# Weight hi/lo split reworked around an accumulating DMA, with new buffer counts for the feed-forward weight pool

A Trainium2 kernel in Tile, reviewed for correctness before it was run.

## The reference

~~~python
import jax, jax.numpy as jnp
from jax import lax
import numpy as np
D_MODEL = 1024
BATCH = 1
SEQ = 512
DEPTH = 1
N_META = 16
CONV_WIDTH = D_MODEL
CONV_KERNEL = 31
RWKV_HEAD = 64
RWKV_HEADS = D_MODEL // RWKV_HEAD
RWKV_WIDTH = RWKV_HEADS * RWKV_HEAD
DECAY_LORA = 64
ICLR_LORA = 64
GATE_LORA = 160
D_FF = 2816
FFN_KERNEL = 3
ALPHA = (2.0 * DEPTH) ** 0.25
BETA = (8.0 * DEPTH) ** -0.25
LN_EPS = 1e-5
GN_EPS = 64e-5
N_RWKV_COLS = 3 * RWKV_WIDTH + DECAY_LORA + ICLR_LORA + GATE_LORA
N_IN = 2 * CONV_WIDTH + N_RWKV_COLS + 2 * D_MODEL
kernel_name = "hybrid_conformer_rwkv7_gated_deepnorm"
def layer_norm(x, g, b, eps=LN_EPS):
    xf = x.astype(jnp.float32)
    mu = jnp.mean(xf, axis=-1, keepdims=True)
    xc = xf - mu
    var = jnp.mean(xc * xc, axis=-1, keepdims=True)
    y = xc * lax.rsqrt(var + eps) * g.astype(jnp.float32) + b.astype(jnp.float32)
    return y.astype(x.dtype)
def causal_dwconv(x, w):
    k, c = w.shape
    return lax.conv_general_dilated(
        x, w[:, None, :].astype(x.dtype), window_strides=(1,), padding=[(k - 1, 0)],
        dimension_numbers=("NWC", "WIO", "NWC"), feature_group_count=c)
def token_shift(p):
    return jnp.pad(p, ((0, 0), (1, 0), (0, 0)))[:, :-1]
def rwkv7_recurrence(r, decay, k, v, a, b):
    bsz, _, h, n = r.shape
    def step(s, inp):
        r_t, w_t, k_t, v_t, a_t, b_t = inp
        sa = jnp.einsum("bhvk,bhk->bhv", s, a_t)
        s = s * w_t[:, :, None, :] + sa[..., None] * b_t[:, :, None, :] + v_t[..., None] * k_t[:, :, None, :]
        y = jnp.einsum("bhvk,bhk->bhv", s, r_t)
        return s, y
    xs = tuple(jnp.moveaxis(z, 1, 0) for z in (r, decay, k, v, a, b))
    s0 = jnp.zeros((bsz, h, n, n), jnp.float32)
    _, ys = lax.scan(step, s0, xs)
    return jnp.moveaxis(ys, 0, 1)
def rwkv7_time_mix(p, mu, w0, w_decay_up, a0, a_up, g_up, k_k, k_a, r_k, lnx_g, lnx_b, w_out):
    bsz, t, _ = p.shape
    h, n, wd = RWKV_HEADS, RWKV_HEAD, RWKV_WIDTH
    p = p + (token_shift(p) - p) * mu
    i1, i2, i3 = wd, 2 * wd, 3 * wd
    i4, i5 = i3 + DECAY_LORA, i3 + DECAY_LORA + ICLR_LORA
    r, k, v = p[..., :i1], p[..., i1:i2], p[..., i2:i3]
    xw, xa, xg = p[..., i3:i4], p[..., i4:i5], p[..., i5:]
    w = -jax.nn.softplus(-(w0 + jnp.tanh(xw) @ w_decay_up)) - 0.5
    a = jax.nn.sigmoid(a0 + xa @ a_up)
    g = jax.nn.sigmoid(xg) @ g_up
    heads = lambda z: z.reshape(bsz, t, h, n).astype(jnp.float32)
    kk = heads(k * k_k)
    kk = kk / jnp.maximum(jnp.sqrt(jnp.sum(kk * kk, axis=-1, keepdims=True)), 1e-12)
    k = k * (1.0 + (a - 1.0) * k_a)
    decay = jnp.exp(-jnp.exp(heads(w)))
    rh, kh, vh, ah = heads(r), heads(k), heads(v), heads(a)
    o = rwkv7_recurrence(rh, decay, kh, vh, -kk, kk * ah)
    o = layer_norm(o, lnx_g.reshape(h, n), lnx_b.reshape(h, n), GN_EPS)
    o = o + jnp.sum(rh * kh * r_k.astype(jnp.float32), axis=-1, keepdims=True) * vh
    o = o.reshape(bsz, t, wd).astype(p.dtype) * g
    return o @ w_out
def conformer_conv(p, conv_dw, conv_dw_b, conv_ln_g, conv_ln_b, w_conv_out):
    c = p[..., :CONV_WIDTH] * jax.nn.sigmoid(p[..., CONV_WIDTH:])
    c = causal_dwconv(c, conv_dw) + conv_dw_b
    c = jax.nn.silu(layer_norm(c, conv_ln_g, conv_ln_b))
    return c @ w_conv_out
def conv_gated_mlp(h, ffn_up, ffn_dw, ffn_down):
    u = causal_dwconv(h @ ffn_up, ffn_dw)
    return (jax.nn.silu(u[..., D_FF:]) * u[..., :D_FF]) @ ffn_down
def setup_inputs(seed: int = 0) -> dict:
    key = jax.random.key(seed)
    ks = iter(jax.random.split(key, 40))
    L, D = DEPTH, D_MODEL
    def nrm(shape, scale):
        return scale * jax.random.normal(next(ks), shape, jnp.float32)
    def gain(shape):
        return 1.0 + nrm(shape, 0.02)
    def unif(shape, lo, hi):
        return jax.random.uniform(next(ks), shape, jnp.float32, minval=lo, maxval=hi)
    return {
        "x": nrm((BATCH, SEQ, D), 1.0),
        "meta_tokens": nrm((N_META, D), 1.0),
        "ln_in_g": gain((D,)),
        "ln_in_b": nrm((D,), 0.02),
        "w_in": nrm((L, D, N_IN), D ** -0.5),
        "b_gate": nrm((L, 2 * D), 0.02),
        "conv_dw": nrm((L, CONV_KERNEL, CONV_WIDTH), CONV_KERNEL ** -0.5),
        "conv_dw_b": nrm((L, CONV_WIDTH), 0.02),
        "conv_ln_g": gain((L, CONV_WIDTH)),
        "conv_ln_b": nrm((L, CONV_WIDTH), 0.02),
        "w_conv_out": nrm((L, CONV_WIDTH, D), CONV_WIDTH ** -0.5),
        "rwkv_mu": unif((L, N_RWKV_COLS), 0.1, 0.9),
        "w0": unif((L, RWKV_WIDTH), -6.5, -1.5),
        "w_decay_up": nrm((L, DECAY_LORA, RWKV_WIDTH), 0.1 * DECAY_LORA ** -0.5),
        "a0": nrm((L, RWKV_WIDTH), 0.1),
        "a_up": nrm((L, ICLR_LORA, RWKV_WIDTH), 0.1 * ICLR_LORA ** -0.5),
        "g_up": nrm((L, GATE_LORA, RWKV_WIDTH), GATE_LORA ** -0.5),
        "k_k": 0.85 + nrm((L, RWKV_WIDTH), 0.02),
        "k_a": gain((L, RWKV_WIDTH)),
        "r_k": -0.04 + nrm((L, RWKV_HEADS, RWKV_HEAD), 0.02),
        "lnx_g": gain((L, RWKV_WIDTH)),
        "lnx_b": nrm((L, RWKV_WIDTH), 0.02),
        "w_rwkv_out": nrm((L, RWKV_WIDTH, D), RWKV_WIDTH ** -0.5),
        "w_o": nrm((L, D, D), BETA * D ** -0.5),
        "ln1_g": gain((L, D)),
        "ln1_b": nrm((L, D), 0.02),
        "ffn_up": nrm((L, D, 2 * D_FF), D ** -0.5),
        "ffn_dw": nrm((L, FFN_KERNEL, 2 * D_FF), FFN_KERNEL ** -0.5),
        "ffn_down": nrm((L, D_FF, D), BETA * D_FF ** -0.5),
        "ln2_g": gain((L, D)),
        "ln2_b": nrm((L, D), 0.02),
    }
def reference(x, meta_tokens, ln_in_g, ln_in_b, w_in, b_gate, conv_dw, conv_dw_b, conv_ln_g,
              conv_ln_b, w_conv_out, rwkv_mu, w0, w_decay_up, a0, a_up, g_up, k_k, k_a, r_k,
              lnx_g, lnx_b, w_rwkv_out, w_o, ln1_g, ln1_b, ffn_up, ffn_dw, ffn_down, ln2_g, ln2_b):
    bsz = x.shape[0]
    meta = jnp.broadcast_to(meta_tokens[None].astype(x.dtype), (bsz, N_META, D_MODEL))
    h = layer_norm(jnp.concatenate([meta, x], axis=1), ln_in_g, ln_in_b)
    c_end = 2 * CONV_WIDTH
    r_end = c_end + N_RWKV_COLS
    for l in range(DEPTH):
        p = h @ w_in[l]
        y_conv = conformer_conv(p[..., :c_end], conv_dw[l], conv_dw_b[l], conv_ln_g[l],
                                conv_ln_b[l], w_conv_out[l])
        y_rwkv = rwkv7_time_mix(p[..., c_end:r_end], rwkv_mu[l], w0[l], w_decay_up[l], a0[l],
                                a_up[l], g_up[l], k_k[l], k_a[l], r_k[l], lnx_g[l], lnx_b[l],
                                w_rwkv_out[l])
        gates = jax.nn.sigmoid(p[..., r_end:] + b_gate[l])
        y = gates[..., :D_MODEL] * y_conv + gates[..., D_MODEL:] * y_rwkv
        h = layer_norm(ALPHA * h + y @ w_o[l], ln1_g[l], ln1_b[l])
        h = layer_norm(ALPHA * h + conv_gated_mlp(h, ffn_up[l], ffn_dw[l], ffn_down[l]),
                       ln2_g[l], ln2_b[l])
    return h[:, N_META:]
_first_inputs = setup_inputs
def setup_inputs(seed=0):
    import zlib
    import numpy as np
    out = dict(_first_inputs(seed))
    spreads = {}
    factors = {'ln_in_b': 2.74,
     'b_gate': 8.0,
     'conv_dw_b': 8.0,
     'conv_ln_g': 8.0,
     'conv_ln_b': 8.0,
     'w_decay_up': 8.0,
     'a0': 8.0,
     'a_up': 8.0,
     'k_k': 8.0,
     'k_a': 8.0,
     'r_k': 8.0,
     'lnx_g': 8.0,
     'lnx_b': 8.0,
     'ln1_g': 2.737,
     'ln1_b': 2.693,
     'ln2_g': 2.933,
     'ln2_b': 2.769}
    for name, (base, spread) in spreads.items():
        noise = np.random.default_rng([zlib.crc32(name.encode()), seed]).standard_normal(out[name].shape)
        drawn = base * np.exp(spread * noise) if base else spread * noise
        out[name] = __import__('jax').numpy.asarray(drawn.astype(out[name].dtype))
    for name, factor in factors.items():
        out[name] = (out[name] * factor).astype(out[name].dtype)
    return out
_narrow_inputs = setup_inputs
def setup_inputs(seed=0):
    out = dict(_narrow_inputs(seed))
    wider = {'conv_ln_g': 3.93,
     'conv_ln_b': 3.71,
     'k_k': 6.05,
     'k_a': 3.91,
     'lnx_g': 5.37,
     'lnx_b': 5.09,
     'ln2_g': 3.28,
     'ln2_b': 3.3}
    for name, times in wider.items():
        mean = out[name].mean()
        out[name] = (mean + times * (out[name] - mean)).astype(out[name].dtype)
    return out
_drawn_inputs = setup_inputs
def setup_inputs(seed=0):
    import zlib
    import numpy as np
    out = dict(_drawn_inputs(seed))
    spreads = {}
    factors = {}
    for name, (base, spread) in spreads.items():
        noise = np.random.default_rng([zlib.crc32(name.encode()), seed]).standard_normal(out[name].shape)
        drawn = base * np.exp(spread * noise) if base else spread * noise
        out[name] = __import__('jax').numpy.asarray(drawn.astype(out[name].dtype))
    for name, factor in factors.items():
        out[name] = (out[name] * factor).astype(out[name].dtype)
    return out
~~~

## The kernel before

This version passed the check below.

Parts that the change does not touch are left out, as marked.

~~~python
from contextlib import ExitStack, nullcontext
from itertools import chain as chain_
import numpy as np
import concourse.bass as bass
import concourse.tile as tile
from concourse import mybir
from concourse.masks import make_identity
from concourse._compat import with_exitstack
F32 = mybir.dt.float32
F32R = mybir.dt.float32r
AF = mybir.ActivationFunctionType
ALU = mybir.AluOpType
PSUM = bass.MemoryType.PSUM
DRAM = bass.MemoryType.DRAM
P = 128
D = 1024
NK = D // P
SEQ = 512
NMETA = 16
T = SEQ + NMETA
HD = 64
NH = 16
NCH = 9
OFF = 64 - NMETA
DFF = 2816
NF = DFF // P
KC = 31
Q0 = 14
NQ = T - Q0
HALF = ((0, 272), (272, 528))
QH = ((14, 272), (272, 528))
C_RW = 2048
C_R, C_K, C_V = C_RW, C_RW + 1024, C_RW + 2048
C_LORA = C_RW + 3072
C_GA = C_LORA + 288
C_GB = C_GA + 1024
ALPHA = 2.0 ** 0.25
LN_EPS = 1e-5
GN_EPS = 64e-5
EXPM05 = float(np.exp(-0.5))
BACK = 3000
NKEEP = 6
GW = 132
SCHEDULE = ("G0 K0 P0 T0 G1 S01 K1 P1 C0 K2 F0 G2 S12 K3 P2 C1 G3 F1 K4 S23 G4 P3 C2 F2 A S34 K5 P4 C3 F3 G5 S4 A "
            "T5 K6 P5 G6 C4 F4 S56 P6 C5 K7 F5 G7 S67 A A A P7 C6 F6 S7 A A C7 A A N A A A A A A A F7")
@with_exitstack
def hybrid_block(ctx: ExitStack, tc: tile.TileContext, a, out, dbg=None):
    nc = tc.nc
    V, S, G, TE = nc.vector, nc.scalar, nc.gpsimd, nc.tensor
# ... lines 50 to 52 left out
    def pool(stack, name, side, **kw):
        return stack.enter_context(tc.tile_pool(name=name, bufs=1, side=side, reuse_waits="tile", **kw))
    front = tc.high_priority
    def back():
        return tc.high_priority(offset=-BACK)
    def behind(ins, first, why):
        tc.add_manual_dep(ins.ins, first.ins.name, mybir.DependencyInfo(mybir.DependencyClass.NoSync,
                                                                mybir.DependencyReason.DATA), reason=why)
    cp = pool(ctx, "const", "left")
    dr = ctx.enter_context(tc.tile_pool(name="scratch", bufs=1, space=DRAM))
    ctx_w, ctx_h, ctx_ps = ExitStack(), ExitStack(), ExitStack()
    wp = pool(ctx_w, "weights", "left")
    hp = pool(ctx_h, "hpool", "left")
    psp = pool(ctx_ps, "ps", "left", space=PSUM)
    def bank(tag, bufs):
        return psp.tile([P, 512], F32, name="ps_" + tag, tag=tag, bufs=bufs)
    gbank = lambda: bank("g", 3)
    xbank = lambda: bank("x", 2)
    abank = lambda: bank("a", 2)
    mbank = lambda: bank("m", 1)
    ident = cp.tile([P, P], F32, name="ident")
    make_identity(nc, ident)
    eps_ln = cp.tile([P, 1], F32, name="eps_ln")
    G.memset(eps_ln, LN_EPS)
    eps_gn = cp.tile([P, 1], F32, name="eps_gn")
    G.memset(eps_gn, GN_EPS)
    ones_d = cp.tile([P, P], F32, name="ones_d")
    G.memset(ones_d, 1.0 / D)
    bones = cp.tile([P, P], F32, name="bones")
    G.memset(bones, 0.0)
    G.memset(bones[0:64, 0:64], 1.0)
    G.memset(bones[64:128, 64:128], 1.0)
    e2 = cp.tile([P, 2], F32, name="e2")
    G.memset(e2, 0.0)
    G.memset(e2[0:64, 0:1], 1.0)
    G.memset(e2[64:128, 1:2], 1.0)
    cmask = cp.tile([P, P], F32, name="cmask")
    G.memset(cmask, 1.0)
    for r0 in (0, 64):
        G.affine_select(out=cmask[r0:r0 + 64, 0:64], in_=cmask[r0:r0 + 64, 0:64], pattern=[[1, 64]],
                        compare_op=ALU.is_gt, fill=0.0, base=0, channel_multiplier=-1)
        G.affine_select(out=cmask[r0:r0 + 64, 64:128], in_=cmask[r0:r0 + 64, 64:128], pattern=[[1, 64]],
                        compare_op=ALU.is_ge, fill=0.0, base=0, channel_multiplier=-1)
    smask = cp.tile([P, NCH, 65], F32, name="smask")
    G.memset(smask, 1.0)
    G.memset(smask[:, :, 0:1], 0.0)
    w0_init = cp.tile([32, 16], F32, name="w0_init")
    V.tensor_tensor(out=w0_init, in0=ident[0:32, 0:16], in1=ident[0:32, 16:32], op=ALU.add)
    prm = cp.tile([P, 128 + 27 + 31 * 8 + 3 * 44], F32, name="prm")
    names = ["w0", "a0", "k_k", "k_a", "r_k", "lnx_g", "lnx_b", "conv_dw_b",
             "conv_ln_g", "conv_ln_b", "ln1_g", "ln1_b"]
    col = {n: 43 + 8 * i for i, n in enumerate(names)}
    C_MU, C_BG, C_CW, C_FW = 16, 139, 155, 155 + 248
    hhi = hp.tile([P, NK, T], F32R, name="hhi")
    hlo = hp.tile([P, NK, T], F32R, name="hlo")
    def pcol(c, j=0, n=1):
        return prm[:, c + j:c + j + n]
    def par(name, j):
        return prm[:, col[name] + j:col[name] + j + 1]
    def split(dst_hi, dst_lo, src, hi_engine="s"):
        if hi_engine == "s":
            S.copy(out=dst_hi, in_=src)
        else:
            V.tensor_copy(out=dst_hi, in_=src)
        V.tensor_tensor(out=dst_lo, in0=src, in1=dst_hi.bitcast(F32), op=ALU.subtract)
    def wsplit(raw_ap, shape, wpool, after=None, bufs=2):
        wpool = wpool or wp
        with nullcontext() if after is not None else front():
            raw = wp.tile(shape, F32, name="wr", tag="wr", bufs=2)
            load = nc.sync.dma_start(out=raw, in_=raw_ap)
            if after is not None:
                behind(load, after, "weights behind the input")
            hi = wpool.tile(shape, F32R, name="wh", tag="wh", bufs=bufs)
            lo = wpool.tile(shape, F32R, name="wl", tag="wl", bufs=bufs)
            split(hi, lo, raw)
        return hi, lo
    def wload(dram, c0, wpool=None, after=None, bufs=2):
        return wsplit(dram[:, c0:c0 + P].rearrange("(k p) n -> p k n", p=P), [P, NK, P], wpool, after, bufs)
    def gemm(ps, w, xh, xl, sl, nk=NK):
        wh, wl = w
        for k in range(nk):
            TE.matmul(ps, wh[:, k, :], xh(k, sl), start=(k == 0), stop=False)
            TE.matmul(ps, wl[:, k, :], xh(k, sl), start=False, stop=False)
            TE.matmul(ps, wh[:, k, :], xl(k, sl), start=False, stop=(k == nk - 1))
    hh = lambda k, sl: hhi[:, k, sl]
    hl = lambda k, sl: hlo[:, k, sl]
    w_in = a["w_in"][0]
    drv = cp.tile([P, 8 * 7 + 27 + 248 + 16 + 120], F32, name="drv")
    D_NKK, D_HKK, D_HKA, D_FKA, D_HW0, D_HA0 = (8 * i for i in range(6))
    D_OMU, D_HCW, D_HBG, D_SCW = 56, 83, 331, 347
    def dcol(c, j=0, n=1):
        return drv[:, c + j:c + j + n]
    def derive(dst, src, n, mul, add=0.0):
        V.tensor_scalar(out=drv[:, dst:dst + n], in0=prm[:, src:src + n], scalar1=mul, scalar2=add,
                        op0=ALU.mult, op1=ALU.add)
    ctx_a1, ctx_a2 = ExitStack(), ExitStack()
    sp = pool(ctx_a2, "scan", "left")
    c_dr = dr.tile([NK, P, NQ], F32, name="c_dr")
    o_dr = dr.tile([NK, P, NQ], F32, name="o_dr")
    g_dr = dr.tile([2 * NK, P, NQ], F32, name="g_dr")
    ya_dr = dr.tile([NK, P, NQ], F32, name="ya_dr")
    def shifted_half(dst, off, w, mi, hf, rows=P):
        t0, t1 = HALF[hf]
        if hf == 0:
            G.memset(dst[:, 0:off + 1], 0.0)
        pt = gbank()
        n = t1 - t0
        gemm(pt[:, :n], w, hh, hl, slice(t0, t1))
        m = n if t1 < T else n - 1
        with front():
            S.activation(out=dst[:rows, off + t0 + 1:off + t0 + 1 + m], in_=pt[:rows, :m], func=AF.Copy,
                         scale=prm[:rows, C_MU + mi:C_MU + mi + 1])
            V.scalar_tensor_tensor(out=dst[:rows, off + t0:off + t1], in0=pt[:rows, :n],
                                   scalar=drv[:rows, D_OMU + mi:D_OMU + mi + 1],
                                   in1=dst[:rows, off + t0:off + t1], op0=ALU.mult, op1=ALU.add)
    def shifted_gemm(dst, off, w, mi, rows=P):
        for hf in range(2):
            shifted_half(dst, off, w, mi, hf, rows)
    lwp = sp.tile([P, T], F32R, name="lwp")
    lap = sp.tile([P, T], F32R, name="lap")
    lg0h = sp.tile([P, T], F32R, name="lg0h")
    lg0l = sp.tile([P, T], F32R, name="lg0l")
    lg1p = sp.tile([96, T], F32R, name="lg1p")
    ctx_l = ExitStack()
    lp = pool(ctx_l, "lora", "right")
    lx = lp.tile([P, T], F32, name="lx")
    lg0 = lp.tile([P, T], F32, name="lg0")
    lg1 = lp.tile([32, T], F32, name="lg1")
    with tc.tile_pool(name="start", bufs=1, side="right", reuse_waits="tile") as st:
        prow = [st.tile([P, P], F32, name=f"prow{i}") for i in range(6)]
        with front():
            xt = []
            for i in range(5):
                n = NMETA if i == 0 else P
                x_t = st.tile([P, D], F32, name=f"x_t{i}")
                src = a["meta_tokens"] if i == 0 else a["x"][0, (i - 1) * P:i * P, :]
                xdma = nc.sync.dma_start(out=x_t[:n], in_=src)
                xt.append((x_t, n))
            vec = lambda n: (a[n] if len(a[n].shape) == 1 else a[n][0]).rearrange("(r p) -> r p", p=P)
            mu = a["rwkv_mu"][0]
            nc.scalar.dma_start(out=prow[0][0:8, :], in_=vec("ln_in_g"))
            nc.scalar.dma_start(out=prow[0][8:16, :], in_=vec("ln_in_b"))
            nc.scalar.dma_start(out=prow[0][16:42, :], in_=mu[0:3328].rearrange("(r p) -> r p", p=P))
            nc.scalar.dma_start(out=prow[0][42:43, 0:32], in_=mu[3328:3360].rearrange("(r p) -> r p", p=32))
            nc.scalar.dma_start(out=prow[0][42:43, 32:128], in_=mu[3232:3328].rearrange("(r p) -> r p", p=96))
        for i, n in enumerate(names):
            src = a[n][0].rearrange("(r q) n -> r (q n)", q=2) if n == "r_k" else vec(n)
            G.dma_start(out=prow[1][8 * i:8 * i + 8, :], in_=src)
        G.dma_start(out=prow[1][96:112, :], in_=vec("b_gate"))
        cw = a["conv_dw"][0].rearrange("j (c p) -> (j c) p", p=P)
        G.dma_start(out=prow[2], in_=cw[0:128])
        G.dma_start(out=prow[3][0:120, :], in_=cw[128:248])
        fw = a["ffn_dw"][0].rearrange("j (c p) -> (j c) p", p=P)
        G.dma_start(out=prow[4][0:88, :], in_=fw[0:88])
        G.dma_start(out=prow[5][0:44, :], in_=fw[88:132])
        def load_params(i, c0, n):
            pt = mbank()
            TE.transpose(pt[:, 0:n], prow[i][0:n, :], ident[0:n, 0:n])
            V.tensor_copy(out=prm[:, c0:c0 + n], in_=pt[:, 0:n])
        def norm(x_t, n):
            stt = st.tile([P, 2, 6], F32, name="stt", bufs=5)
            for i in range(2):
                V.bn_stats(out=stt[:n, i, :], in_=x_t[:n, 512 * i:512 * i + 512])
            mv = st.tile([P, 2], F32, name="mv", bufs=5)
            V.bn_aggr(out=mv[:n], in_=stt[:n])
            rs = st.tile([P, 1], F32, name="rs", bufs=5)
# ... lines 219 to 222 left out
        def to_channels(hf):
            t0, t1 = HALF[hf]
            for c in range(NK):
                pt = gbank()
                cols = 0
                for x_t, n in xt[0:3] if hf == 0 else xt[3:5]:
                    TE.transpose(pt[:, cols:cols + n], x_t[0:n, c * P:(c + 1) * P], ident[0:n, 0:n])
                    cols += n
                hf_t = st.tile([P, 272], F32, name="hf_t", bufs=3)
                S.activation(out=hf_t[:, :cols], in_=pt[:, :cols], func=AF.Identity,
                             scale=prm[:, c:c + 1], bias=prm[:, 8 + c:9 + c])
                split(hhi[:, c, t0:t1], hlo[:, c, t0:t1], hf_t[:, :cols], "v")
        with front():
            for x_t, n in xt[0:3]:
# ... lines 237 to 242 left out
        lora = ((lx, P), (lg0, P), (lg1, 32))
        wl_ = [wload(w_in, C_LORA + P * i, after=xdma) for i in range(2)]
        for i in range(2):
            shifted_half(lora[i][0], 0, wl_[i], 24 + i, 0)
        to_channels(1)
        for i in range(2):
            shifted_half(lora[i][0], 0, wl_[i], 24 + i, 1)
        shifted_gemm(lg1, 0, wload(w_in, C_LORA + 2 * P), 26, 32)
        c0 = 43
        for i, n in ((1, 112), (2, 128), (3, 120), (4, 88), (5, 44)):
# ... lines 253 to 267 left out
    S.activation(out=lx[0:64, :], in_=lx[0:64, :], func=AF.Tanh)
    S.copy(out=lwp[0:64, :], in_=lx[0:64, :])
    V.tensor_tensor(out=lwp[64:128, :], in0=lx[0:64, :], in1=lwp[0:64, :].bitcast(F32), op=ALU.subtract)
    S.copy(out=lap[64:128, :], in_=lx[64:128, :])
    V.tensor_tensor(out=lap[0:64, :], in0=lx[64:128, :], in1=lap[64:128, :].bitcast(F32), op=ALU.subtract)
    for t_ in (lg0, lg1):
        S.activation(out=t_, in_=t_, func=AF.Tanh, scale=0.5)
        V.tensor_scalar(out=t_, in0=t_, scalar1=0.5, scalar2=0.5, op0=ALU.mult, op1=ALU.add)
    split(lg0h, lg0l, lg0)
    for r0 in (0, 32):
        S.copy(out=lg1p[r0:r0 + 32, :], in_=lg1)
    V.tensor_tensor(out=lg1p[64:96, :], in0=lg1, in1=lg1p[0:32, :].bitcast(F32), op=ALU.subtract)
    ctx_l.close()
    wul = [sp.tile([P, 2, P], F32R, name=f"wul{i}") for i in range(2)]
# ... lines 282 to 284 left out
    def rkv(p):
        k = ra.tile([P, OFF + T], F32, name="k", bufs=2)
        v = ra.tile([P, 64 + OFF + T], F32, name="v", bufs=2)
        r = ra.tile([P, OFF + T], F32, name="r", bufs=2)
        for i, (dst, c, off) in enumerate(((k, C_K, OFF), (v, C_V, OFF + 64), (r, C_R, OFF))):
            shifted_gemm(dst, off, wload(w_in, c + P * p), p + (8, 16, 0)[i])
        return r, k, v
    def prep(p, r, k, v):
        wur = ra.tile([P, 2, P], F32, name="wur", bufs=1)
# ... lines 294 to 296 left out
        wuh = ra.tile([P, 2, P], F32R, name="wuh", bufs=1)
        wl_p = wul[p % 2]
        S.copy(out=wuh, in_=wur)
        for i, rw in enumerate((slice(0, 64), slice(64, 128))):
            G.tensor_tensor(out=wl_p[rw, i, :], in0=wur[rw, i, :], in1=wuh[rw, i, :].bitcast(F32), op=ALU.subtract)
        E = ra.tile([P, NCH, 65], F32, name="E")
        cum = ra.tile([P, NCH, 65], F32, name="cum")
        Ei = ra.tile([P, NCH, 65], F32, name="Ei")
        th = ra.tile([P, OFF + T], F32, name="th")
        G.memset(E, 0.0)
        G.memset(th[:, 0:OFF], 0.0)
        for hf, (t0, t1) in enumerate(HALF):
# ... lines 309 to 312 left out
            if hf == 0:
                S.activation(out=E[:, 0, 65 - NMETA:65], in_=pt[:, 0:NMETA], func=AF.Tanh, scale=0.5,
                             bias=dcol(D_HW0, p))
                S.activation(out=E[:, 1:5, 1:65], in_=pt[:, NMETA:272].rearrange("p (c t) -> p c t", t=64),
                             func=AF.Tanh, scale=0.5, bias=dcol(D_HW0, p))
            else:
                S.activation(out=E[:, 5:9, 1:65], in_=pt[:, 0:256].rearrange("p (c t) -> p c t", t=64),
                             func=AF.Tanh, scale=0.5, bias=dcol(D_HW0, p))
# ... lines 321 to 331 left out
        lc = sp.tile([P, NCH], F32, name="lc", bufs=2)
        V.tensor_copy(out=lc, in_=E[:, :, 64])
        AR = sp.tile([P, NCH, P], F32, name="AR", bufs=2)
        BK = ra.tile([P, NCH, P], F32, name="BK", bufs=1)
# ... lines 336 to 343 left out
        sq = ra.tile([P, 640], F32, name="sq", tag="tmp", bufs=2)[:, 0:OFF + T]
# ... lines 345 to 347 left out
        rk = ra.tile([P, 640], F32, name="rk", tag="tmp", bufs=2)[:, 0:OFF + T]
# ... lines 349 to 355 left out
        nsc = ra.tile([P, 5, 2], F32, name="nsc", bufs=2)
# ... lines 357 to 361 left out
        nsb = ra.tile([P, 640], F32, name="nsb", tag="tmp", bufs=2).rearrange("p (c h n) -> p c h n", h=2, n=HD)
        S.copy(out=nsb[0:66, 0], in_=nsc[0:66, 0, :].unsqueeze(2).broadcast_to([66, 2, HD]))
        S.copy(out=nsb[:, 1:5], in_=nsc[:, 1:5, :].unsqueeze(3).broadcast_to([P, 4, 2, HD]))
        for g0, g1, c0, c1 in ((0, 3, 0, 5), (3, 5, 5, NCH)):
            pt = abank()
# ... lines 367 to 372 left out
        bv = sp.tile([P, NQ], F32, name="bv", bufs=2)
# ... lines 374 to 379 left out
        Gt = sp.tile([P, 2, NCH, GW], F32, name="Gt", bufs=2)
# ... lines 381 to 394 left out
        BT = sp.tile([P, NCH, P], F32, name="BT", bufs=2)
        UV = sp.tile([P, NCH, P], F32, name="UV", bufs=2)
        G.memset(UV[0:64], 0.0)
        for c0, c1 in ((0, 1), (1, 5), (5, 9)):
            pt = abank()
            for c in range(c0, c1):
                TE.transpose(pt[:, P * (c - c0):P * (c - c0 + 1)], BK[:, c, :], ident)
            S.copy(out=BT[:, c0:c1, :], in_=pt[:, 0:P * (c1 - c0)].rearrange("p (c x) -> p c x", x=P))
            pt = abank()
            for c in range(c0, c1):
                TE.transpose(pt[:, P * (c - c0):P * (c - c0 + 1)], v[:, 64 * c:64 * c + P], ident)
            S.copy(out=UV[64:128, c0:c1, :], in_=pt[64:128, 0:P * (c1 - c0)].rearrange("p (c x) -> p c x", x=P))
        return dict(p=p, AR=AR, G=Gt, BT=BT, UV=UV, lc=lc, bv=bv)
    a21 = sp.tile([P, 4, P], F32, name="a21")
    t22 = sp.tile([P, 4, P], F32, name="t22")
    G.memset(a21, 0.0)
    G.memset(t22, 0.0)
    def solve(pr, extra=()):
        Gt = pr["G"]
        dA = dr.tile([2, 16, 32, 32], F32, name="dA", bufs=2)
        dB = dr.tile([16, 32, 32], F32, name="dB", bufs=2)
        dA0 = dr.tile([2, 16, 16], F32, name="dA0", bufs=2)
        dT = dr.tile([2, 16, 32, 32], F32, name="dT", bufs=2)
        dT0 = dr.tile([32, 16], F32, name="dT0", bufs=2)
# ... lines 419 to 425 left out
        L = sp.tile([P, 32, 32], F32, name="L")
        W = sp.tile([P, 8, 32], F32, name="W")
        L0 = sp.tile([32, 16, 16], F32, name="L0")
        W0 = sp.tile([32, 16], F32, name="W0")
        a21s = sp.tile([P, 4, 32], F32, name="a21s", tag="s22", bufs=2)
# ... lines 431 to 437 left out
        for i in range(4):
            S.copy(out=a21[32 * i:32 * i + 32, :, 32 * i:32 * i + 32], in_=a21s[32 * i:32 * i + 32])
        G.memset(W, 0.0)
        w_flat = W.rearrange("p j t -> p (j t)")
# ... lines 442 to 444 left out
        tmp = sp.tile([P, 96], F32, name="stmp")
# ... lines 446 to 468 left out
    def merge(pr, dT, dT0):
        Gt = pr["G"]
        blk = [slice(0, 32), slice(32, 64)]
        t11 = sp.tile([P, 4, 32], F32, name="t11")
        t22s = sp.tile([P, 4, 32], F32, name="t22s", tag="s22", bufs=2)
# ... lines 474 to 480 left out
        t11n = sp.tile([P, 4, 32], F32, name="t11n")
        V.transpose(out=t11n.rearrange("p u t -> p (u t)"), in_=t11.rearrange("p u t -> p (u t)"))
        for i in range(4):
            S.copy(out=t22[32 * i:32 * i + 32, :, 32 * i:32 * i + 32], in_=t22s[32 * i:32 * i + 32])
        pt = mbank()
        for u in range(4):
            TE.matmul(pt[:, 32 * u:32 * u + 32], a21[:, u, :], t11n[:, u, :], start=True, stop=True)
        pp = sp.tile([P, 4, 32], F32, name="pp")
        S.copy(out=pp, in_=pt[:, 0:P].rearrange("p (u t) -> p u t", t=32))
        pt = mbank()
        for u in range(4):
            TE.matmul(pt[0:32, P * u:P * u + P], pp[:, u, :], t22[:, u, :], start=True, stop=True)
        S.copy(out=Gt[0:32, :, 1:9, 32:64], in_=pt[0:32, :].rearrange("p (h c t) -> p h c t", h=2, t=32))
    Rz = [sp.tile([P, P], F32, name=f"Rz{i}") for i in range(2)]
    Sb = [sp.tile([P, P], F32, name=f"Sb{i}") for i in range(2)]
    for t_ in Rz + Sb:
        G.memset(t_, 0.0)
    def chain(pr):
        Y = sp.tile([P, 5, P], F32, name="Y", bufs=2)
# ... lines 500 to 507 left out
        X = xbank()
        keys(X, 0, True)
        for c in range(NCH):
            y0 = 0 if c % 2 == 1 else 64
            yo = Y[y0:y0 + 64, (c + 1) // 2, :]
            if c > 0:
                mm(X[:, 0:P], pr["AR"][:, c, :], Sb[(c - 1) % 2], False)
                keys(X, c, False)
            R = Rz[c % 2]
            S.copy(out=R[0:64, :], in_=X[0:64, 0:P])
            if c > 0:
                S.copy(out=yo, in_=X[64:128, 0:P])
            for h in range(2):
                mm(X[0:66, at(1, h)], Gt[:, h, c, 0:66], R[:, half[h]], False)
            S.copy(out=UV[0:64, c, :], in_=X[0:64, P:2 * P])
            if c < NCH - 1:
                Xn = xbank()
                mm(Xn[:, 2 * P:3 * P], pr["BT"][:, c, :], UV[:, c, :], True)
                for h in range(2):
                    o, n = Sb[c % 2][half[h], half[h]], Xn[half[h], at(2, h)]
                    if c == 0:
                        S.copy(out=o, in_=n)
                    else:
                        V.scalar_tensor_tensor(out=o, in0=Sb[(c - 1) % 2][half[h], half[h]],
                                               scalar=lc[half[h], c - 1:c], in1=n, op0=ALU.mult, op1=ALU.add)
            for h in range(2):
                mm(X[0:66, at(3, h)], Gt[:, h, c, 66:132], UV[:, c, half[h]], False)
            if c > 0:
                V.tensor_tensor(out=yo, in0=yo, in1=X[0:64, 3 * P:4 * P], op=ALU.add)
            else:
                S.copy(out=yo, in_=X[0:64, 3 * P:4 * P])
            X = Xn
        return Y
    def finish(pr, Y):
# ... lines 542 to 544 left out
        bs = sp.tile([P, ng, 2, 3], F32, name="gbs", bufs=2)
        for i in range(ng):
            V.bn_stats(out=bs[:, i].rearrange("p a b -> p (a b)"), in_=yv[:, i, :])
        mv = sp.tile([P, 4, ng], F32, name="gmv", bufs=2)
# ... lines 549 to 564 left out
        gur = sp.tile([P, 2, P], F32, name="gur", bufs=1)
# ... lines 566 to 568 left out
        guh = sp.tile([P, 2, P], F32R, name="guh", bufs=1)
        gul = sp.tile([P, P], F32R, name="gul", bufs=1)
        S.copy(out=guh[:, 0, :], in_=gur[:, 0, :])
        S.copy(out=guh[0:96, 1, :], in_=gur[0:96, 1, :])
        G.tensor_tensor(out=gul, in0=gur[:, 0, :], in1=guh[:, 0, :].bitcast(F32), op=ALU.subtract)
        G.tensor_tensor(out=guh[32:64, 1, :], in0=gur[32:64, 1, :], in1=guh[32:64, 1, :].bitcast(F32),
                        op=ALU.subtract)
        on = sp.tile([P, NQ], F32, name="on", bufs=2)
# ... lines 577 to 589 left out
    def glu(j):
        w2 = wload(w_in, 1024 + P * j)
        w1 = wload(w_in, P * j)
        cpad = ra.tile([P, 2, (KC - 1 + T) // 2], F32, name="cpad", bufs=3)
        G.memset(cpad[:, :, 0:KC // 2], 0.0)
# ... lines 595 to 609 left out
    def conv(j, cpad):
        m0, NM, HT = Q0 // 2, NQ // 2, KC // 2
        n0, n1 = NM + HT, NM + HT - 1
        d0 = ra.tile([P, n0], F32, name="cd0", bufs=1)
        d1 = ra.tile([P, n1], F32, name="cd1", bufs=1)
        x0, x1 = cpad[:, 0, m0:], cpad[:, 1, m0:]
        cs_ = ra.tile([P, NM], F32, name="csh", bufs=1)
        ev = ra.tile([P, 2, NM], F32, name="cev", bufs=1)
        acc = ra.tile([P, NQ], F32, name="cacc", bufs=1)
# ... lines 619 to 621 left out
        for i in range(1, HT + 1):
            yield V.scalar_tensor_tensor(out=cs_, in0=x1[:, i:i + NM],
                                         scalar=dcol(D_SCW, 8 * i + j) if i < HT else dcol(D_HCW, 8 * 2 * i + j),
                                         in1=cs_, op0=ALU.mult, op1=ALU.add)
        yp = pair(acc)
        for i in range(HT + 1):
            for b, d in ((0, d0), (1, d1)):
                if 2 * i + b < KC:
                    lasttap = 2 * i + b + 2 >= KC
                    yield V.scalar_tensor_tensor(out=yp[:, b, :] if lasttap else ev[:, b, :], in0=d[:, i:i + NM],
                                                 scalar=dcol(D_HCW, 8 * (2 * i + b) + j),
                                                 in1=cs_ if i == 0 else ev[:, b, :], op0=ALU.mult, op1=ALU.add)
        nc.sync.dma_start(out=c_dr[j], in_=acc)
    def gate(j):
        w = wload(w_in, C_GA + P * j)
        gt = sp.tile([P, NQ], F32, name="gt", bufs=2)
        for t0, t1 in QH:
# ... lines 639 to 647 left out
    def conv_norm():
        rb = pool(ctx_b1, "conv", "right")
        zt = lambda dt, name: rb.tile([P, NQ], dt, name=name, tag="z", bufs=17)
        cs = []
        csum = rb.tile([P, NQ], F32, name="csum")
# ... lines 653 to 660 left out
        qsum = rb.tile([P, NQ], F32, name="qsum")
        rstd = rb.tile([P, NQ], F32, name="rstd")
# ... lines 663 to 667 left out
        for j in range(NK):
            sq = qsum if j == 0 else zt(F32, "csq")
            S.activation(out=sq, in_=cs[j], func=AF.Square)
            if j > 0:
# ... lines 672 to 678 left out
        for j in range(NK):
# ... lines 680 to 682 left out
            zl.append(zt(F32R, "zl"))
            split(zh[j], zl[j], cs[j])
        return rb, zh, zl
    raw, prs, solved, ys, cpads = {}, {}, {}, {}, {}
    gates = list(range(16))
    for step in SCHEDULE.split():
        what, p, q = step[0], int(step[1:2] or 0), int(step[2:] or -1)
        if what == "K":
            raw[p] = rkv(p)
        elif what == "P":
            prs[p] = prep(p, *raw.pop(p))
        elif what == "S":
            solved[p] = solve(prs[p], conv(q, cpads.pop(q)) if q >= 0 else ())
        elif what == "C":
            with front():
# ... lines 698 to 712 left out
    for j in range(NK):
        ga = rb.tile([P, NQ], F32, name="ga", bufs=2)
        nc.sync.dma_start(out=ga, in_=g_dr[j])
        w = wload(a["w_conv_out"][0], P * j)
        for sl, n in qsl:
            pt = gbank()
# ... lines 719 to 728 left out
    ot = lambda dt, name: op.tile([P, NQ], dt, name=name, tag="ot", bufs=16)
    yt = lambda dt, name: mp.tile([P, NQ], dt, name=name, tag="yt", bufs=16)
    oh, ol, yh, yl = [], [], [], []
    for j in range(NK):
        o_t = op.tile([P, NQ], F32, name="o_t", bufs=2)
        nc.sync.dma_start(out=o_t, in_=o_dr[j])
        oh.append(ot(F32R, "oh"))
        ol.append(ot(F32R, "ol"))
        split(oh[j], ol[j], o_t)
    for j in range(NK):
        gb_ = op.tile([P, NQ], F32, name="gb_", bufs=2)
        nc.sync.dma_start(out=gb_, in_=g_dr[8 + j])
        ya = op.tile([P, NQ], F32, name="ya", bufs=2)
        nc.sync.dma_start(out=ya, in_=ya_dr[j])
        w = wload(a["w_rwkv_out"][0], P * j)
        yh.append(yt(F32R, "yh"))
        yl.append(yt(F32R, "yl"))
        for sl, n in qsl:
            pt = gbank()
            gemm(pt[:, :n], w, lambda k, s: oh[k][:, s], lambda k, s: ol[k][:, s], sl)
            with front():
                V.scalar_tensor_tensor(out=gb_[:, sl], in0=gb_[:, sl], scalar=1.0, in1=pt[:, :n],
                                       op0=ALU.add, op1=ALU.mult)
            V.tensor_tensor(out=ya[:, sl], in0=ya[:, sl], in1=gb_[:, sl], op=ALU.add)
            S.activation(out=yh[j][:, sl], in_=ya[:, sl], func=AF.Copy, scale=0.5)
            V.scalar_tensor_tensor(out=yl[j][:, sl], in0=ya[:, sl], scalar=0.5, in1=yh[j][:, sl].bitcast(F32),
                                   op0=ALU.mult, op1=ALU.subtract)
    ctx_o.close()
    h1h, h1l = hhi[:, :, Q0:T], hlo[:, :, Q0:T]
    ctx_f = ExitStack()
    fw = pool(ctx_f, "upw", "left")
    kept = [wload(a["w_o"][0], P * j, mp, bufs=NKEEP) for j in range(NKEEP)]
    half_tile = lambda name, n, bufs: mp.tile([P, 258], F32, name=name, bufs=bufs)[:, :n]
    for (t0, t1), (sl, n) in zip(QH, qsl):
        pm, pv = abank(), abank()
        xs = []
        s1, s2 = half_tile("s1", n, 1), half_tile("s2", n, 1)
        for j in range(NK):
            w = kept[j] if j < NKEEP else wload(a["w_o"][0], P * j)
            pt = gbank()
            gemm(pt[:, :n], w, lambda k, s: yh[k][:, s], lambda k, s: yl[k][:, s], sl)
            x1 = half_tile("x1", n, 10)
            with front():
                V.scalar_tensor_tensor(out=x1, in0=hlo[:, j, t0:t1].bitcast(F32), scalar=ALPHA,
                                       in1=pt[:, :n], op0=ALU.mult, op1=ALU.add)
                V.scalar_tensor_tensor(out=x1, in0=hhi[:, j, t0:t1].bitcast(F32), scalar=ALPHA,
                                       in1=x1, op0=ALU.mult, op1=ALU.add)
            xs.append(x1)
            if j > 0:
                V.tensor_tensor(out=s1, in0=xs[0] if j == 1 else s1, in1=x1, op=ALU.add)
        TE.matmul(pm[:, :n], ones_d, s1, start=True, stop=True)
        with front():
            for j in range(NK):
                V.tensor_tensor(out=xs[j], in0=xs[j], in1=pm[:, :n], op=ALU.subtract)
                sq = s2 if j == 0 else half_tile("xsq", n, 2)
                S.activation(out=sq, in_=xs[j], func=AF.Square)
                if j > 0:
                    V.tensor_tensor(out=s2, in0=s2, in1=sq, op=ALU.add)
            TE.matmul(pv[:, :n], ones_d, s2, start=True, stop=True)
            rs1 = mp.tile([P, 258], F32, name="rs1")[:, :n]
            S.activation(out=rs1, in_=pv[:, :n], func=AF.Sqrt, bias=eps_ln)
            V.reciprocal(out=rs1, in_=rs1)
            for j in range(NK):
                V.tensor_tensor(out=xs[j], in0=xs[j], in1=rs1, op=ALU.mult)
                S.activation(out=xs[j], in_=xs[j], func=AF.Identity, scale=par("ln1_g", j), bias=par("ln1_b", j))
                split(h1h[:, j, sl], h1l[:, j, sl], xs[j], "s")
    dump("h1", h1h.bitcast(F32))
    fl = ExitStack()
    ctx_b2.close()
    fp = pool(fl, "ffn", "right")
    hidh = fp.tile([P, NF, SEQ], F32R, name="hidh")
    hidl = fp.tile([P, NF, SEQ], F32R, name="hidl")
    res = fp.tile([P, 4, D], F32, name="res")
    ctx_u = ExitStack()
    up = pool(ctx_u, "up", "right")
    def up_block(js):
        us = {}
        ws = [(j, i) for j in js for i in range(2)]
        wt = {x: wload(a["ffn_up"][0], DFF * x[1] + P * x[0], fw if x[1] else wp) for x in ws}
        pu = {x: up.tile([P, NQ], F32, name="pu", bufs=4) for x in ws}
        for sl, n in qsl:
            for x in ws:
                pt = gbank()
                gemm(pt[:, :n], wt[x], lambda k, s: h1h[:, k, s], lambda k, s: h1l[:, k, s], sl)
                with front():
                    S.copy(out=pu[x][:, sl], in_=pt[:, :n])
        for j, i in ws:
            m = NF * i + j
            u = up.tile([P, SEQ], F32, name="u", bufs=3)
            p_ = pu[(j, i)]
            V.tensor_scalar(out=u, in0=p_[:, 0:SEQ], scalar1=pcol(C_FW, m), scalar2=None, op0=ALU.mult)
            for t in (1, 2):
                V.scalar_tensor_tensor(out=u, in0=p_[:, t:t + SEQ], scalar=pcol(C_FW, 44 * t + m), in1=u,
                                       op0=ALU.mult, op1=ALU.add)
            us[i] = u
            if i == 1:
                S.activation(out=us[1], in_=us[1], func=AF.Silu)
                V.tensor_tensor(out=us[0], in0=us[0], in1=us[1], op=ALU.mult)
                split(hidh[:, j, :], hidl[:, j, :], us[0])
    up_block([0, 1])
    for j in range(2, NF):
        c = j - 2
        if c < NK:
            h1 = up.tile([P, SEQ], F32, name="h1", bufs=2)
            V.tensor_tensor(out=h1, in0=h1h[:, c, 2:NQ].bitcast(F32), in1=h1l[:, c, 2:NQ].bitcast(F32), op=ALU.add)
        up_block([j])
        if c < NK:
            pt = abank()
            for t in range(4):
                TE.transpose(pt[:, P * t:P * t + P], h1[:, P * t:P * t + P], ident)
            V.tensor_copy(out=res[:, :, P * c:P * c + P], in_=pt.rearrange("p (t x) -> p t x", x=P))
    ctx_u.close()
    ctx_ps.close()
    dn = pool(fl, "down", "right")
    psf = pool(fl, "psf", "left", space=PSUM)
    g2 = dn.tile([P, D], F32, name="g2")
    b2 = dn.tile([P, D], F32, name="b2")
    nc.scalar.dma_start(out=g2, in_=a["ln2_g"][0].partition_broadcast(P))
    nc.scalar.dma_start(out=b2, in_=a["ln2_b"][0].partition_broadcast(P))
    acc = [[psf.tile([P, 512], F32, name="psf", tag="f", bufs=8) for _ in range(2)] for _ in range(4)]
    wd = [wsplit(a["ffn_down"][0, P * k:P * k + P, :], [P, D], fw if k % 2 else wp) for k in range(NF)]
    def down(k, t, d):
        ts = slice(P * t, P * t + P)
        ds = slice(512 * d, 512 * d + 512)
        TE.matmul(acc[t][d], hidh[:, k, ts], wd[k][0][:, ds], start=(k == 0), stop=False)
        TE.matmul(acc[t][d], hidl[:, k, ts], wd[k][0][:, ds], start=False, stop=False)
        TE.matmul(acc[t][d], hidh[:, k, ts], wd[k][1][:, ds], start=False, stop=(k == NF - 1))
    for k in range(NF - 4):
        for t in range(4):
            for d in range(2):
                down(k, t, d)
    for t in range(4):
        x2 = dn.tile([P, D], F32, name="x2", bufs=2)
        st2 = dn.tile([P, 2, 6], F32, name="st2", bufs=2)
        for d in range(2):
            for k in range(NF - 4, NF):
                down(k, t, d)
            ds = slice(512 * d, 512 * d + 512)
            V.scalar_tensor_tensor(out=x2[:, ds], in0=res[:, t, ds], scalar=ALPHA, in1=acc[t][d],
                                   op0=ALU.mult, op1=ALU.add)
            V.bn_stats(out=st2[:, d, :], in_=x2[:, ds])
        mv2 = dn.tile([P, 2], F32, name="mv2", bufs=2)
        V.bn_aggr(out=mv2, in_=st2)
        rs2 = dn.tile([P, 1], F32, name="rs2", bufs=2)
        S.activation(out=rs2, in_=mv2[:, 1:2], func=AF.Sqrt, bias=eps_ln)
        V.reciprocal(out=rs2, in_=rs2)
        for d in range(2):
            ds = slice(512 * d, 512 * d + 512)
            V.scalar_tensor_tensor(out=x2[:, ds], in0=x2[:, ds], scalar=mv2[:, 0:1], in1=g2[:, ds],
                                   op0=ALU.subtract, op1=ALU.mult)
            V.scalar_tensor_tensor(out=x2[:, ds], in0=x2[:, ds], scalar=rs2, in1=b2[:, ds],
                                   op0=ALU.mult, op1=ALU.add)
            nc.sync.dma_start(out=out[0, P * t:P * t + P, ds], in_=x2[:, ds])
    fl.close()
    ctx_f.close()
    ctx_h.close()
    ctx_w.close()
_INS = ["x", "meta_tokens", "ln_in_g", "ln_in_b", "w_in", "b_gate", "conv_dw", "conv_dw_b", "conv_ln_g",
        "conv_ln_b", "w_conv_out", "rwkv_mu", "w0", "w_decay_up", "a0", "a_up", "g_up", "k_k", "k_a", "r_k",
        "lnx_g", "lnx_b", "w_rwkv_out", "w_o", "ln1_g", "ln1_b", "ffn_up", "ffn_dw", "ffn_down", "ln2_g", "ln2_b"]
def kernel(**inputs):
    import concourse.bacc as bacc
    from concourse.bass_utils import run_bass_kernel_spmd
    nc = bacc.Bacc("TRN2", target_bir_lowering=False, num_devices=1)
    arrays, aps = {}, {}
    for name in _INS:
        v = np.ascontiguousarray(inputs[name])
        arrays[f"in_{name}_dram"] = v
        aps[name] = nc.dram_tensor(f"in_{name}_dram", v.shape, mybir.dt.from_np(v.dtype), kind="ExternalInput").ap()
    out = nc.dram_tensor("out_0_dram", (1, SEQ, D), F32, kind="ExternalOutput").ap()
    with tile.TileContext(nc) as tc:
        hybrid_block(tc, aps, out)
    r = run_bass_kernel_spmd(nc, [arrays], core_ids=[0])
    return r.results[0]["out_0_dram"]
~~~

## The change

The change takes the residual of every weight split off the vector engine. ScalarE writes the rounded high part and its negation, and a GpSimd-issued accumulating DMA then adds the original weight from DRAM onto the negation, which leaves the low part. In the feed-forward phases the second weight pool keeps one high/low pair instead of two, which returns SBUF space. The three-product matmul scheme is kept as it was.

~~~diff
--- before.py
+++ after.py
@@ -119,13 +119,15 @@
         wpool = wpool or wp
         with nullcontext() if after is not None else front():
             raw = wp.tile(shape, F32, name="wr", tag="wr", bufs=2)
             load = nc.sync.dma_start(out=raw, in_=raw_ap)
+            hi = wpool.tile(shape, F32R, name="wh", tag="wh", bufs=bufs)
+            lo = wpool.tile(shape, F32R, name="wl", tag="wl", bufs=bufs)
             if after is not None:
                 behind(load, after, "weights behind the input")
-            hi = wpool.tile(shape, F32R, name="wh", tag="wh", bufs=bufs)
-            lo = wpool.tile(shape, F32R, name="wl", tag="wl", bufs=bufs)
-            split(hi, lo, raw)
+            S.copy(out=hi, in_=raw)
+            S.mul(out=lo, in_=raw, mul=-1.0)
+            G.dma_start(out=lo, in_=raw_ap, accum_op=ALU.add)
         return hi, lo
     def wload(dram, c0, wpool=None, after=None, bufs=2):
         return wsplit(dram[:, c0:c0 + P].rearrange("(k p) n -> p k n", p=P), [P, NK, P], wpool, after, bufs)
     def gemm(ps, w, xh, xl, sl, nk=NK):
@@ -803,9 +805,9 @@
     up = pool(ctx_u, "up", "right")
     def up_block(js):
         us = {}
         ws = [(j, i) for j in js for i in range(2)]
-        wt = {x: wload(a["ffn_up"][0], DFF * x[1] + P * x[0], fw if x[1] else wp) for x in ws}
+        wt = {x: wload(a["ffn_up"][0], DFF * x[1] + P * x[0], fw if x[1] else wp, bufs=2 - x[1]) for x in ws}
         pu = {x: up.tile([P, NQ], F32, name="pu", bufs=4) for x in ws}
         for sl, n in qsl:
             for x in ws:
                 pt = gbank()
@@ -845,9 +847,9 @@
     b2 = dn.tile([P, D], F32, name="b2")
     nc.scalar.dma_start(out=g2, in_=a["ln2_g"][0].partition_broadcast(P))
     nc.scalar.dma_start(out=b2, in_=a["ln2_b"][0].partition_broadcast(P))
     acc = [[psf.tile([P, 512], F32, name="psf", tag="f", bufs=8) for _ in range(2)] for _ in range(4)]
-    wd = [wsplit(a["ffn_down"][0, P * k:P * k + P, :], [P, D], fw if k % 2 else wp) for k in range(NF)]
+    wd = [wsplit(a["ffn_down"][0, P * k:P * k + P, :], [P, D], fw if k % 2 else wp, bufs=2 - k % 2) for k in range(NF)]
     def down(k, t, d):
         ts = slice(P * t, P * t + P)
         ds = slice(512 * d, 512 * d + 512)
         TE.matmul(acc[t][d], hidh[:, k, ts], wd[k][0][:, ds], start=(k == 0), stop=False)
~~~

## The check

The check is the build for the chip, then a run in the instruction-level simulator with its race detector on. The run must end, and the outputs must be finite and agree with the reference within bounds. The ways it can end:

A. it passes
B. a data race: two accesses to the same memory (SBUF, PSUM or DRAM) that nothing orders, a PSUM bank conflict among them
C. a semaphore race: a wait that different increments can meet, or an increment or clear that is not ordered with a wait and can change what the wait sees
D. deadlock or hang: instructions wait on each other for ever, whether the build finds the cycle, the simulator stops, or the run times out
E. NaN or inf turns up in an output or on the way
F. wrong values: finite, but they differ from the reference by more than the check allows
G. a read of memory that was never written or still holds another tile's data, or an access out of bounds
H. the build refuses the kernel: no space, an operand or instruction that the hardware rules do not allow, or a check of the builder such as low-precision accumulation
I. the chip stops the program with an error

## The review, before the run

**Slots in `fw` during `up_block` (least trusted place).** `wt` now passes `bufs=2 - x[1]`. The gate-side weights (`x[1] == 1`, pool `fw`) therefore have one slot each for `wh` and `wl`.

The call `up_block([0, 1])` builds `ws = [(0,0),(0,1),(1,0),(1,1)]`. It needs two pairs from `wp`, which has two slots. It also needs two pairs from `fw`, which now has one.

The consuming loop is `for sl, n in qsl: for x in ws:`, so each weight is read in both column halves. Numbering the `pt = gbank()` tiles in code order gives:
- First half: #1 (0,0), #2 (0,1), #3 (1,0), #4 (1,1).
- Second half: #5 (0,0), #6 (0,1), #7 (1,0), #8 (1,1).

The waits are then:
- #4 needs `wt[(1,1)]`. Its `S.copy(out=hi, in_=raw)` needs the only `wh` slot in `fw`.
- That slot belongs to `wt[(0,1)]`, whose last reader is the gemm into #6.
- #6 has the same PSUM tag `g` as #4 and comes later. Tiles of one tag are first written in code order, so #6 cannot be written before #4.

So #4 waits for `wt[(1,1)]`, which waits for the release of `wt[(0,1)]`, which waits for #6, which waits for #4. The three `g` banks do not help, because the order of first writes blocks, not the number of banks. Reordering other ready TensorE work does not break the cycle either. Before the change, `fw` had two slots and both pairs were resident. The later `up_block([j])` calls need one `fw` pair each and are fine.

**Slots in the down projection.** `wd` uses `bufs=2 - k % 2`. For k below 18, each weight is finished before the next of its pool is needed. The tail walks k = 18..21 inside each `(t, d)`, so code order wants 19 and 21 in `fw` together. Here the eight `acc` banks already exist. All `down(19, t, d)` can be scheduled ahead of any `down(21, ...)`, since each bank only needs its own k order. This is tight but not a cycle.

**Order on `lo`.** `S.mul(out=lo, ...)` writes it, the accumulating DMA reads and rewrites it, and the matmuls read it. All are tracked accesses to one tile, so Tile places the waits. Each destination element is named once, and the DRAM weight is only read. No race found.

**`raw`.** It is read by two ScalarE instructions and then released. The DMA reads `raw_ap`, not the tile. Safe.

**Moved `tile()` calls.** A slot is taken at the first write, so moving them ahead of `behind` changes nothing.

**Numerics.** `S.mul` by -1.0 rounds to F32R symmetrically, so `lo` starts as exactly `-hi`. Adding the full F32 weight gives the old residual. If the DMA cast its source to F32R before the add, `lo` would become 0 and the low-weight product would vanish. That would be an accuracy loss, and the shown code does not settle it.

**DMA legality.** The Trainium skill's "DMA: Bandwidth & Descriptors" says that both accumulate and cast need the GpSimd path, and that an F32R destination always casts. The issuing engine is right. Whether both may be combined is not stated, so some risk of refusal remains. The wide-matrix load has 512-byte runs, 8 per partition, which is modest.

**Shapes and space.** `hi`, `lo` and `raw_ap` agree for `[P, NK, P]` and `[P, D]`. Both shapes are 4 KiB per partition. SBUF use only falls.

**Uninitialised reads.** `S.mul` fills all of `lo` before the accumulate. Safe.

Chances: A 6%, B 1%, C 1%, D 79%, E 1%, F 4%, G 1%, H 6%, I 1%.

Forecast: D.

## The result

The version deadlocked.

~~~text
DeadlockException: Deadlock detected!
Tile wh_10335 (needed by I-10337, InstTensorCopy from kernel.py::127) is waiting for a slot of tag 'wh' (without tag= or offset=, a tile's tag is its name) of pool 'upw' (bufs=1); all of that tag's slots are held by wh_10321.
Tile wl_10336 (needed by I-10338, InstActivation from kernel.py::128) is waiting for a slot of tag 'wl' (without tag= or offset=, a tile's tag is its name) of pool 'upw' (bufs=1); all of that tag's slots are held by wl_10322.
Tile wr_10585 (needed by I-10586, InstDMACopy from kernel.py::122) is waiting for a slot of tag 'wr' (without tag= or offset=, a tile's tag is its name) of pool 'weights' (bufs=2); all of that tag's slots are held by wr_10333, wr_10578.
Tile wh_10580 (needed by I-10582, InstTensorCopy from kernel.py::127) is waiting for a slot of tag 'wh' (without tag= or offset=, a tile's tag is its name) of pool 'weights' (bufs=2); all of that tag's slots are held by wh_10314, wh_10328.
Tile wl_10581 (needed by I-10583, InstActivation from kernel.py::128) is waiting for a slot of tag 'wl' (without tag= or offset=, a tile's tag is its name) of pool 'weights' (bufs=2); all of that tag's slots are held by wl_10315, wl_10329.
If the tiles on a line above must be live at the same time, raise bufs= for their tag or give some of them another tag.
  line 901, in kernel: with tile.TileContext(nc) as tc:
~~~

## The repair

A later version passed the same check. Against the failing version:

~~~diff
--- before.py
+++ after.py
@@ -109,33 +109,36 @@
         return prm[:, c + j:c + j + n]
     def par(name, j):
         return prm[:, col[name] + j:col[name] + j + 1]
     def split(dst_hi, dst_lo, src, hi_engine="s"):
         if hi_engine == "s":
             S.copy(out=dst_hi, in_=src)
         else:
             V.tensor_copy(out=dst_hi, in_=src)
         V.tensor_tensor(out=dst_lo, in0=src, in1=dst_hi.bitcast(F32), op=ALU.subtract)
-    def wsplit(raw_ap, shape, wpool, after=None, bufs=2):
+    def wsplit(raw_ap, shape, wpool, after=None, bufs=2, add=False):
         wpool = wpool or wp
         with nullcontext() if after is not None else front():
             raw = wp.tile(shape, F32, name="wr", tag="wr", bufs=2)
             load = nc.sync.dma_start(out=raw, in_=raw_ap)
             hi = wpool.tile(shape, F32R, name="wh", tag="wh", bufs=bufs)
             lo = wpool.tile(shape, F32R, name="wl", tag="wl", bufs=bufs)
             if after is not None:
                 behind(load, after, "weights behind the input")
             S.copy(out=hi, in_=raw)
-            S.mul(out=lo, in_=raw, mul=-1.0)
-            G.dma_start(out=lo, in_=raw_ap, accum_op=ALU.add)
+            if add:
+                S.mul(out=lo, in_=raw, mul=-1.0)
+                G.dma_start(out=lo, in_=raw_ap, accum_op=ALU.add)
+            else:
+                V.tensor_tensor(out=lo, in0=raw, in1=hi.bitcast(F32), op=ALU.subtract)
         return hi, lo
-    def wload(dram, c0, wpool=None, after=None, bufs=2):
-        return wsplit(dram[:, c0:c0 + P].rearrange("(k p) n -> p k n", p=P), [P, NK, P], wpool, after, bufs)
+    def wload(dram, c0, wpool=None, after=None, bufs=2, add=False):
+        return wsplit(dram[:, c0:c0 + P].rearrange("(k p) n -> p k n", p=P), [P, NK, P], wpool, after, bufs, add)
     def gemm(ps, w, xh, xl, sl, nk=NK):
         wh, wl = w
         for k in range(nk):
             TE.matmul(ps, wh[:, k, :], xh(k, sl), start=(k == 0), stop=False)
             TE.matmul(ps, wl[:, k, :], xh(k, sl), start=False, stop=False)
             TE.matmul(ps, wh[:, k, :], xl(k, sl), start=False, stop=(k == nk - 1))
     hh = lambda k, sl: hhi[:, k, sl]
     hl = lambda k, sl: hlo[:, k, sl]
     w_in = a["w_in"][0]
@@ -283,19 +286,19 @@
     wul = [sp.tile([P, 2, P], F32R, name=f"wul{i}") for i in range(2)]
     for t_ in wul:
         G.memset(t_.bitcast(F32), 0.0)
     ra = pool(ctx_a1, "proj", "right")
     def rkv(p):
         k = ra.tile([P, OFF + T], F32, name="k", bufs=2)
         v = ra.tile([P, 64 + OFF + T], F32, name="v", bufs=2)
         r = ra.tile([P, OFF + T], F32, name="r", bufs=2)
         for i, (dst, c, off) in enumerate(((k, C_K, OFF), (v, C_V, OFF + 64), (r, C_R, OFF))):
-            shifted_gemm(dst, off, wload(w_in, c + P * p), p + (8, 16, 0)[i])
+            shifted_gemm(dst, off, wload(w_in, c + P * p, add=True), p + (8, 16, 0)[i])
         return r, k, v
     def prep(p, r, k, v):
         wur = ra.tile([P, 2, P], F32, name="wur", bufs=1)
         for i, n in enumerate(("w_decay_up", "a_up")):
             for r0 in (0, 64):
                 nc.sync.dma_start(out=wur[r0:r0 + 64, i, :], in_=a[n][0, :, P * p:P * p + P])
         wuh = ra.tile([P, 2, P], F32R, name="wuh", bufs=1)
         wl_p = wul[p % 2]
         S.copy(out=wuh, in_=wur)
@@ -584,20 +587,20 @@
             n = t1 - t0
             TE.matmul(pg[:, :n], guh[:, 0, :], lg0h[:, t0:t1], start=True, stop=False)
             TE.matmul(pg[:, :n], gul, lg0h[:, t0:t1], start=False, stop=False)
             TE.matmul(pg[:, :n], guh[:, 0, :], lg0l[:, t0:t1], start=False, stop=False)
             TE.matmul(pg[:, :n], guh[0:96, 1, :], lg1p[:, t0:t1], start=False, stop=True)
             V.tensor_tensor(out=on[:, t0 - Q0:t1 - Q0], in0=pg[:, :n], in1=on[:, t0 - Q0:t1 - Q0], op=ALU.mult)
         nc.sync.dma_start(out=o_dr[p], in_=on)
     pair = lambda x: x.rearrange("p (m two) -> p two m", two=2)
     def glu(j):
-        w2 = wload(w_in, 1024 + P * j)
-        w1 = wload(w_in, P * j)
+        w2 = wload(w_in, 1024 + P * j, add=True)
+        w1 = wload(w_in, P * j, add=True)
         cpad = ra.tile([P, 2, (KC - 1 + T) // 2], F32, name="cpad", bufs=3)
         G.memset(cpad[:, :, 0:KC // 2], 0.0)
         col2 = lambda t: (KC - 1 + t) // 2
         for t0, t1 in HALF:
             n = t1 - t0
             pt = gbank()
             gemm(pt[:, :n], w2, hh, hl, slice(t0, t1))
             with front():
                 S.activation(out=cpad[:, :, col2(t0):col2(t1)], in_=pair(pt[:, :n]), func=AF.Tanh, scale=0.5)
@@ -629,19 +632,19 @@
         for i in range(HT + 1):
             for b, d in ((0, d0), (1, d1)):
                 if 2 * i + b < KC:
                     lasttap = 2 * i + b + 2 >= KC
                     yield V.scalar_tensor_tensor(out=yp[:, b, :] if lasttap else ev[:, b, :], in0=d[:, i:i + NM],
                                                  scalar=dcol(D_HCW, 8 * (2 * i + b) + j),
                                                  in1=cs_ if i == 0 else ev[:, b, :], op0=ALU.mult, op1=ALU.add)
         nc.sync.dma_start(out=c_dr[j], in_=acc)
     def gate(j):
-        w = wload(w_in, C_GA + P * j)
+        w = wload(w_in, C_GA + P * j, add=True)
         gt = sp.tile([P, NQ], F32, name="gt", bufs=2)
         for t0, t1 in QH:
             pt = gbank()
             n = t1 - t0
             gemm(pt[:, :n], w, hh, hl, slice(t0, t1))
             with front():
                 S.activation(out=gt[:, t0 - Q0:t1 - Q0], in_=pt[:, :n], func=AF.Tanh, scale=0.5,
                              bias=dcol(D_HBG, j))
         nc.sync.dma_start(out=g_dr[j], in_=gt)
@@ -800,19 +803,19 @@
     fp = pool(fl, "ffn", "right")
     hidh = fp.tile([P, NF, SEQ], F32R, name="hidh")
     hidl = fp.tile([P, NF, SEQ], F32R, name="hidl")
     res = fp.tile([P, 4, D], F32, name="res")
     ctx_u = ExitStack()
     up = pool(ctx_u, "up", "right")
     def up_block(js):
         us = {}
         ws = [(j, i) for j in js for i in range(2)]
-        wt = {x: wload(a["ffn_up"][0], DFF * x[1] + P * x[0], fw if x[1] else wp, bufs=2 - x[1]) for x in ws}
+        wt = {x: wload(a["ffn_up"][0], DFF * x[1] + P * x[0], fw if x[1] else wp) for x in ws}
         pu = {x: up.tile([P, NQ], F32, name="pu", bufs=4) for x in ws}
         for sl, n in qsl:
             for x in ws:
                 pt = gbank()
                 gemm(pt[:, :n], wt[x], lambda k, s: h1h[:, k, s], lambda k, s: h1l[:, k, s], sl)
                 with front():
                     S.copy(out=pu[x][:, sl], in_=pt[:, :n])
         for j, i in ws:
             m = NF * i + j
@@ -842,19 +845,19 @@
     ctx_u.close()
     ctx_ps.close()
     dn = pool(fl, "down", "right")
     psf = pool(fl, "psf", "left", space=PSUM)
     g2 = dn.tile([P, D], F32, name="g2")
     b2 = dn.tile([P, D], F32, name="b2")
     nc.scalar.dma_start(out=g2, in_=a["ln2_g"][0].partition_broadcast(P))
     nc.scalar.dma_start(out=b2, in_=a["ln2_b"][0].partition_broadcast(P))
     acc = [[psf.tile([P, 512], F32, name="psf", tag="f", bufs=8) for _ in range(2)] for _ in range(4)]
-    wd = [wsplit(a["ffn_down"][0, P * k:P * k + P, :], [P, D], fw if k % 2 else wp, bufs=2 - k % 2) for k in range(NF)]
+    wd = [wsplit(a["ffn_down"][0, P * k:P * k + P, :], [P, D], fw if k % 2 else wp) for k in range(NF)]
     def down(k, t, d):
         ts = slice(P * t, P * t + P)
         ds = slice(512 * d, 512 * d + 512)
         TE.matmul(acc[t][d], hidh[:, k, ts], wd[k][0][:, ds], start=(k == 0), stop=False)
         TE.matmul(acc[t][d], hidl[:, k, ts], wd[k][0][:, ds], start=False, stop=False)
         TE.matmul(acc[t][d], hidh[:, k, ts], wd[k][1][:, ds], start=False, stop=(k == NF - 1))
     for k in range(NF - 4):
         for t in range(4):
             for d in range(2):
~~~

## Which parts matter

Each of these was run through the same check:

- only the part of the repair at lines 118 to 118 (from `def wsplit(raw_ap, shape, wpool, after=None, bufs=2):`) of the failing version: deadlocked, as before
- only the part of the repair at lines 809 to 851 (from `wt = {x: wload(a["ffn_up"][0], DFF * x[1] + P * x[0], fw if x[1] else `) of the failing version: passed the check

## Why

The fault is the slot count in this line of `up_block`:

`wt = {x: wload(a["ffn_up"][0], DFF * x[1] + P * x[0], fw if x[1] else wp, bufs=2 - x[1]) for x in ws}`

For `x[1] == 1` it gives `bufs=1`, so pool `fw` (named `upw`) has one slot for `wh` and one for `wl`. The call `up_block([0, 1])` makes four loads in the order (0,0), (0,1), (1,0), (1,1). The second and fourth both go to `fw`.

The numbers confirm the place. One `wsplit` call uses seven numbers: `raw`, load, `hi`, `lo`, copy, mul, DMA. The tiles `wh_10314`, `wh_10321`, `wh_10328` and `wh_10335` are seven apart and alternate between `weights` and `upw`, so they are those four loads in order.

The last load ends at 10339. After it come 4 `pu` tiles, 8 gemms of 26 numbers each (bank, 24 matmuls, copy) and 24 numbers of convolution and split. The `h1` tile and its add take 2 more. That is 238, so the next load begins at 10578. The tile `wr_10578` is therefore load (2,0) of `up_block([2])`, and `wr_10585` is load (2,1).

In code order the holder is `wh_10321`, weight (0,1), and the waiter is the later `wh_10335`, weight (1,1). The loop `for sl, n in qsl:` runs outside `for x in ws:`, so (0,1) is read by gemms 2 and 6, and (1,1) by gemms 4 and 8.

- The slot of (0,1) is free only after gemm 6.
- Gemm 4 cannot start until I-10337 has filled the high part of (1,1), nor finish until I-10338 and the DMA after it have filled the low part. Both instructions wait for slots that (0,1) holds.
- Gemm 6 writes a later tile of PSUM tag `g` than gemm 4, and tiles of one tag are first written in code order. Gemm 6 therefore waits for gemm 4.

The cycle is closed. The message does not print the `g` step; it follows from that ordering rule.

The other lines of the message are consequences. `wh_10314` and `wh_10328` are still needed by gemms 5 and 7, which also come after gemm 4, so `wh_10580` waits. `wr_10333` and `wr_10578` are held by copies that cannot run, so `wr_10585` waits.

The runs of parts decide the repair. The part at lines 809 to 851, which drops both `bufs=` arguments, passed alone. It restores two slots in `fw`, so both gate-side pairs can be resident through both halves. That cures the cycle rather than hiding it.

The signature line of `wsplit` alone still deadlocked. The `add` flag, the vector-engine fallback and the `add=True` calls are absent from the part that passed, so they are not needed to cure this failure. The passing part kept the accumulating DMA for every weight that goes through `wsplit`, so neither that DMA nor its numerics is a fault under this check.

The passing part changed the `wd` line together with the `wt` line. Whether `bufs=2 - k % 2` in the down projection would also have deadlocked is not settled; restoring only the `wt` line is not run.

## On a chip

The build stops before any program exists, so nothing of this version could reach a chip. The cycle comes from the single slot together with the code order that Tile keeps for tag `g`, and is not a checker's caution. The skill page "Debugging Trainium Hangs" names an unsatisfiable set of dependencies or waits as a usual cause of kernel hangs, so the same order and single slot forced by hand should hang; that is not run.

## The review in hindsight

The review was right, in letter and in cause. The deciding step was to write out the four loads of `up_block([0, 1])` and number the eight gemms over both halves. It then set "#6 has the same PSUM tag `g` as #4 and comes later" against the single `wh` slot. The tool's holder and waiter, `wh_10321` and `wh_10335`, are the two weights it named.

It also saw that the later `up_block([j])` calls need only one pair from `fw`, and that more PSUM banks would not help because the order of first writes is what blocks.

Two doubts it left open, about a cast and an accumulate in one DMA, were settled as far as this check goes by the passing part, which kept that DMA in every `wsplit` call. Its verdict on the down projection, "This is tight but not a cycle", was neither confirmed nor refuted: both `bufs` arguments were only ever restored together.

## What to carry to other kernels

When a change lowers `bufs`, count the tiles of that tag that must be live together in the widest call, not in the common one. Here `up_block([j])` needs one pair and `up_block([0, 1])` needs two.

If an outer loop passes over the same set of tiles twice, every tile of the set stays live until the second pass. Also check whether the holder's last reader must come after the waiter's first reader through another tag, such as a shared PSUM tag.
